# A change to a kernel

A Trainium2 kernel in Tile. Each change is traced through the code before it is run; then its result is given, and at the end why.

## The inputs

From the reference program:

~~~python
D_MODEL = 1024
BATCH = 1
SEQ = 512
DEPTH = 2
HEAD_DIM = 64
D_MIX = D_MODEL
N_HEADS_FOX = D_MIX // (2 * HEAD_DIM)
N_HEADS_DIL = D_MIX // (2 * HEAD_DIM)
D_FOX = N_HEADS_FOX * HEAD_DIM
D_DIL = N_HEADS_DIL * HEAD_DIM
N_IN = 4 * D_FOX + N_HEADS_FOX + 4 * D_DIL
PLE_DIM = 256
ROPE_THETA = 500000.0
ROPE_DIM = HEAD_DIM // 4
DILATED_PATTERNS = ((128, 1), (512, 4), (2048, 16))
BLOCK = 128
EPS = 1e-6
NEG = -1e30
FORGET_BIAS_INIT = 3.0
kernel_name = "fox_dilated_hybrid_heads"
_drawn_inputs = setup_inputs
def setup_inputs(seed: int = 0) -> dict:
    key = jax.random.key(seed)
    ks = jax.random.split(key, 12)
    f32 = jnp.float32
    x = jax.random.normal(ks[0], (BATCH, SEQ, D_MODEL), f32)
    p = jax.random.normal(ks[1], (DEPTH, BATCH, SEQ, PLE_DIM), f32)
    positions = jnp.broadcast_to(jnp.arange(SEQ, dtype=jnp.int32), (BATCH, SEQ))
    norm_g = 1.0 + 0.05 * jax.random.normal(ks[2], (DEPTH, D_MODEL), f32)
    w_in = jax.random.normal(ks[3], (DEPTH, D_MODEL, N_IN), f32) * D_MODEL ** -0.5
    b_f = FORGET_BIAS_INIT + 0.1 * jax.random.normal(ks[4], (DEPTH, N_HEADS_FOX), f32)
    qk_norm_g = 1.0 + 0.05 * jax.random.normal(ks[5], (DEPTH, 4, HEAD_DIM), f32)
    w_out = jax.random.normal(ks[6], (DEPTH, D_MIX, D_MODEL), f32) * D_MIX ** -0.5
    w_ple = jax.random.normal(ks[7], (DEPTH, PLE_DIM, D_MODEL), f32) * PLE_DIM ** -0.5
    ple_norm_g = 1.0 + 0.05 * jax.random.normal(ks[8], (DEPTH, D_MODEL), f32)
    w_ple_gate = jax.random.normal(ks[9], (DEPTH, D_MODEL, D_MODEL), f32) * D_MODEL ** -0.5
    return {"x": x, "p": p, "positions": positions, "norm_g": norm_g, "w_in": w_in,
            "b_f": b_f, "qk_norm_g": qk_norm_g, "w_out": w_out, "w_ple": w_ple,
            "ple_norm_g": ple_norm_g, "w_ple_gate": w_ple_gate}
def setup_inputs(seed=0):
    import zlib
    import numpy as np
    out = dict(_drawn_inputs(seed))
    spreads = {}
    factors = {'norm_g': 3.386, 'b_f': 57.072, 'qk_norm_g': 5.062, 'ple_norm_g': 15.858}
    for name, (base, spread) in spreads.items():
        noise = np.random.default_rng([zlib.crc32(name.encode()), seed]).standard_normal(out[name].shape)
        drawn = base * np.exp(spread * noise) if base else spread * noise
        out[name] = __import__('jax').numpy.asarray(drawn.astype(out[name].dtype))
    for name, factor in factors.items():
        out[name] = (out[name] * factor).astype(out[name].dtype)
    return out
~~~

## The kernel

This version passes the check below.

~~~python
import math
from contextlib import ExitStack
import numpy as np
import concourse.bass as bass
import concourse.tile as tile
from concourse import mybir
F32 = mybir.dt.float32
F32R = mybir.dt.float32r
I32 = mybir.dt.int32
AF = mybir.ActivationFunctionType
ALU = mybir.AluOpType
AX = mybir.AxisListType
PSUM = bass.MemoryType.PSUM
P = 128
S = 512
D = 1024
DEPTH = 2
NK = D // P
NT = S // P
NPAIR = 8
NDIL = 4
HD = 64
EPS = 1e-6
BIG = 1e30
QW = 384
QW0 = 392
SLOT = 3 * QW0
NSLOT = 5
NRAW = 3
WARM = 9
PZ = 2
ON_POOL = ()
C2S, C3A, C3B, CG = 5, 1, 7, 5
LATE = 0
PA, PB, PC = 0, 1, 2
HALF_PI = float(np.float32(math.pi / 2))
PI_SAFE = 3.1415925
def two_pi_parts():
    parts, rest = [], 2.0 * math.pi
    for _ in range(5):
        e = math.floor(math.log2(rest))
        q = 2.0 ** (e - 4)
        c = math.floor(rest / q) * q
        parts.append(c)
        rest -= c
    parts.append(float(np.float32(rest)))
    return parts
def constants():
    i = np.arange(P)[:, None]
    j = np.arange(P)[None, :]
    ident = (i == j).astype(np.float32)
    causal = np.where(j <= i, 0.0, BIG)
    blocks = []
    for b in (3, 2, 1, 0):
        dist = b * P + i - j
        c = (dist <= 128).astype(int) + (dist % 4 == 0) + (dist % 16 == 0)
        c = np.where(dist >= 0, c, 0)
        blocks.append(np.where(c > 0, -np.log(np.maximum(c, 1)), BIG))
    md = np.concatenate(blocks, axis=1)
    return np.ascontiguousarray(
        np.concatenate([ident, causal, md], axis=1).astype(np.float32))
NCST = 2 * P + S
INV_FREQ = (1.0, 0.1939227432012558, 0.03760603070259094, 0.007292664609849453,
            0.0014142135623842478, 0.00027424818836152554, 5.3182957344688475e-05,
            1.0313385246263351e-05)
class InOrder:
    def __init__(self, tc, eng):
        self.tc, self.eng = tc, eng
    def matmul(self, *a, **k):
        return self.tc.keep_in_program_order(self.eng.matmul(*a, **k))
    def transpose(self, *a, **k):
        return self.tc.keep_in_program_order(self.eng.transpose(*a, **k))
class Weights:
    def __init__(self, nc, wp, rp, specs):
        self.nc, self.wp, self.rp, self.specs = nc, wp, rp, specs
        self.n_dma = self.n_conv = 0
        self.raw = {}
        self.tiles = {}
        self.own = {}
        self.at = (0, 0)
        self.by_slice = 0
        self.slots = []
        self.freed = set()
    def load(self):
        i = self.n_dma
        if i >= len(self.specs) or i - self.n_conv >= NRAW:
            return False
        name, src = self.specs[i]
        n = src.shape[1] * src.shape[2]
        r = self.rp.tile([P, SLOT], F32, tag="raw", name="raw")
        self.nc.sync.dma_start(r[:, :n].rearrange("p (a b) -> p a b", a=src.shape[1]), src)
        self.raw[i] = (r, n)
        self.n_dma += 1
        return True
    def slice_load(self):
        i, k = self.at
        name, src = self.specs[i]
        m = src.shape[2]
        if k == 0:
            n = src.shape[1] * m
            self.raw[i] = (self.rp.tile([P, SLOT], F32, tag="raw", name="raw"), n)
            self.n_dma = i + 1
        self.nc.sync.dma_start(self.raw[i][0][:, k * m:(k + 1) * m], src[:, k, :])
        self.at = (i, k + 1) if k + 1 < src.shape[1] else (i + 1, 0)
    def slice_conv(self):
        i, k = self.n_conv, self.by_slice
        name, src = self.specs[i]
        a, m = src.shape[1:]
        n = a * m
        if k == 0:
            self.cur = self.slot(name, a, n)
        hi, lo = self.cur
        sl = slice(k * m, (k + 1) * m)
        self.split(hi[:, sl], lo[:, sl], self.raw[i][0][:, sl])
        self.by_slice += 1
        if self.by_slice == a:
            self.raw.pop(i)
            self.n_conv, self.by_slice = i + 1, 0
    def slot(self, name, a, n):
        hi = self.wp.tile([P, SLOT], F32R, tag="whi", name="whi")
        lo = self.wp.tile([P, SLOT], F32R, tag="wlo", name="wlo")
        self.tiles[name] = (hi[:, :n].rearrange("p (a b) -> p a b", a=a),
                            lo[:, :n].rearrange("p (a b) -> p a b", a=a))
        self.slots.append(name)
        return hi, lo
    def split(self, hi, lo, r):
        eng = self.nc.gpsimd if self.n_conv in ON_POOL else self.nc.vector
        if self.n_conv == 0 and self.by_slice < 2:
            self.first = self.nc.vector.tensor_copy(hi, r)
        else:
            self.nc.scalar.activation(hi, r, AF.Copy)
        self.lo = eng.tensor_tensor(lo, r, hi.bitcast(F32), op=ALU.subtract)
    def ready(self):
        if self.n_conv >= len(self.specs):
            return False
        if self.specs[self.n_conv][0] in self.own:
            return True
        i = len(self.slots) - NSLOT
        return i < 0 or self.slots[i] in self.freed
    def pump(self, count=1):
        for _ in range(count):
            if not self.ready():
                return
            self.conv()
    def conv(self):
        nc = self.nc
        i = self.n_conv
        while self.n_dma <= i:
            self.load()
        name, src = self.specs[i]
        r, n = self.raw.pop(i)
        a = src.shape[1]
        if name in self.own:
            for k, (hi, lo) in enumerate(zip(*self.own[name])):
                self.split(hi, lo, r[:, k * n // a:(k + 1) * n // a])
        else:
            hi, lo = self.slot(name, a, n)
            self.split(hi[:, :n], lo[:, :n], r[:, :n])
        self.n_conv += 1
        while self.load():
            pass
    def get(self, name):
        while name not in self.tiles:
            assert self.ready(), name
            self.conv()
        return self.tiles[name]
    def done(self, name):
        self.freed.add(name)
def trunk(tc, ap):
    nc = tc.nc
    V, A, G, T = nc.vector, nc.scalar, nc.gpsimd, InOrder(tc, nc.tensor)
    ctx = ExitStack()
    with ctx:
        cp = ctx.enter_context(tc.tile_pool(name="cp", bufs=1))
        wp = ctx.enter_context(tc.tile_pool(name="wp", bufs=NSLOT))
        rp = ctx.enter_context(tc.tile_pool(name="rp", bufs=NRAW))
        zp = ctx.enter_context(tc.tile_pool(name="zp", bufs=5))
        tp = ctx.enter_context(tc.tile_pool(name="tp", bufs=2))
        sp = ctx.enter_context(tc.tile_pool(name="sp", bufs=4))
        psA = ctx.enter_context(tc.tile_pool(name="psA", bufs=2, space=PSUM))
        psM = ctx.enter_context(tc.tile_pool(name="psM", bufs=2, space=PSUM))
        psS = ctx.enter_context(tc.tile_pool(name="psS", bufs=4, space=PSUM))
        dp = ctx.enter_context(tc.tile_pool(name="dp", bufs=1, space=bass.MemoryType.DRAM))
        def ptile(pool, tag):
            return pool.tile([P, S], F32, tag=tag, name=tag)
        def pair(pool, tag):
            return [ptile(pool, tag) for _ in range(2)]
        specs = []
        for l in range(DEPTH):
            for p in range(NPAIR):
                src = ap["wq0"][l] if p == 0 else ap["wq"][l, p - 1]
                for s, (k0, k1) in enumerate(((0, 3), (3, 6), (6, 8))):
                    specs.append((("q", l, p, s), src[:, k0:k1, :]))
                specs.append((("g", l, p), ap["wg"][l, p]))
            for d in range(NK):
                specs.append((("o", l, d), ap["wo"][l, d]))
            specs.append((("pt", l), ap["pT"][l]))
            for d in range(NK):
                if d % 4 == 0:
                    specs.append((("p", l, d // 4), ap["wple"][l, d // 4]))
                specs.append((("pg", l, d), ap["wpg"][l, d]))
        W = Weights(nc, wp, rp, specs)
        X = [cp.tile([P, NK, S], F32R, name=f"X{i}") for i in range(2)]
        Y = [cp.tile([P, NK, S], F32R, name=f"Y{i}") for i in range(2)]
        U = [cp.tile([P, S], F32, name=f"U{i}") for i in range(NK)]
        cst = cp.tile([P, NCST], F32, name="cst")
        ident = cst[:, 0:P]
        causal = cst[:, P:2 * P]
        mask_dil = cst[:, 2 * P:]
        tri = cp.tile([P, 4 * P], F32R, name="tri")
        lf = cp.tile([P, NT, 40], F32R, name="lf")
        invf = cp.tile([P, 8], F32, name="invf")
        gn = cp.tile([P, DEPTH, NK], F32, name="gn")
        gp = cp.tile([P, DEPTH, NK], F32, name="gp")
        gq = cp.tile([P, DEPTH, 4], F32, name="gq")
        gr = cp.tile([P, DEPTH, 2, 16], F32, name="gr")
        bf = cp.tile([P, DEPTH, 8], F32, name="bf")
        posi = cp.tile([P, NT], I32, name="posi")
        cosT = cp.tile([P, NT, 8], F32, name="cosT")
        sinT = cp.tile([P, NT, 8], F32, name="sinT")
        nsinT = cp.tile([P, NT, 8], F32, name="nsinT")
        Cg = cp.tile([P, NT, 4, 16], F32, name="Cg")
        Sg = cp.tile([P, NT, 4, 16], F32, name="Sg")
        mhalf = cp.tile([P, 1], F32, name="mhalf")
        ones1 = cp.tile([P, 1], F32, name="ones1")
        acc = cp.tile([P, S], F32, name="acc")
        Rh = cp.tile([P, S], F32, name="Rh")
        V2 = [cp.tile([P, NT, 2, P], F32R, name=f"V2{i}") for i in range(2)]
        QQ = [cp.tile([P, S], F32R, name=f"QQ{i}") for i in range(2)]
        KK = [cp.tile([P, S], F32R, name=f"KK{i}") for i in range(2)]
        MF = cp.tile([P, 20, P], F32, name="MF")
        PT = [cp.tile([P, 13, P], F32R, name=f"PT{i}") for i in range(2)]
        for l in range(DEPTH):
            W.own[("pt", l)] = (QQ, KK)
        fx = cp.tile([P, NT, 8], F32, name="fx")
        hs = dp.tile([NK, P, S], F32, name="hs")
        cd = dp.tile([8, S], F32, name="cd")
        ang = cp.tile([P, NT, 8], F32, name="ang")
        quarter = cp.tile([P, 1], F32, name="quarter")
        def rope_angles():
            pf = sp.tile([P, NT], F32, tag="pf", name="pf", bufs=1)
            G.tensor_copy(pf, posi)
            G.tensor_tensor(ang, pf[:, :, None].to_broadcast([P, NT, 8]),
                            invf[:, None, :].to_broadcast([P, NT, 8]), op=ALU.mult)
            magic = 1.5 * 2.0 ** 23
            two_pi = float(np.float32(2.0 * math.pi))
            kk, pr = sinT, cosT
            for parts in (two_pi_parts(), (two_pi, 2.0 * math.pi - two_pi)):
                G.tensor_scalar(kk, ang, 1.0 / (2.0 * math.pi), magic, op0=ALU.mult, op1=ALU.add)
                G.tensor_scalar(kk, kk, magic, 1.0, op0=ALU.subtract, op1=ALU.mult)
                for c in parts:
                    G.tensor_scalar(pr, kk, c, 1.0, op0=ALU.mult, op1=ALU.mult)
                    G.tensor_tensor(ang, ang, pr, op=ALU.subtract)
            G.tensor_scalar(ang, ang, PI_SAFE, -PI_SAFE, op0=ALU.min, op1=ALU.max)
            G.memset(quarter, HALF_PI)
        xs = ap["xT"]
        warm = QQ[0]
        V.memset(warm[:, :P].bitcast(F32), 0.0)
        V.memset(ones1, 0.0)
        wps = ptile(psM, "psM")
        A.activation(mhalf, ones1, AF.Exp)
        for i in range(WARM):
            T.matmul(wps, warm[:, :P], warm[:, None, :P].to_broadcast([P, NT, P]), start=True,
                     stop=True)
        A.dma_start(gn, ap["gn"])
        A.dma_start(posi, ap["pos"])
        for d in range(NK):
            nc.sync.dma_start(U[d], xs[d])
            if d < 6:
                W.slice_load()
        for i, v in enumerate(INV_FREQ):
            G.memset(invf[:, i:i + 1], v)
        rope_angles()
        V.memset(mhalf, -0.5)
        V.memset(ones1, 1.0)
        G.memset(tri[:, P:].bitcast(F32), 1.0)
        G.memset(lf.bitcast(F32), 0.0)
        def small_loads():
            for dst, name in ((cst, "cst"), (gp, "gp"), (gq, "gq")):
                nc.sync.dma_start(dst, ap[name])
            for l in range(DEPTH):
                a = ap["qkg"]
                nc.sync.dma_start(gr[:, l], bass.AP(tensor=a.tensor, offset=a.offset + (l * 4 + 2) * HD,
                                              ap=[[0, P], [HD, 2], [1, 16]]))
                a = ap["bf"]
                nc.sync.dma_start(bf[:, l], bass.AP(tensor=a.tensor, offset=a.offset + l * 8,
                                              ap=[[0, P], [1, 8]]))
        def scale_columns():
            V.scalar_tensor_tensor(tri[:, 0:P], causal, 1.0, ident, op0=ALU.min,
                                   op1=ALU.add)
            for l in range(DEPTH):
                for kind in (2, 3):
                    for b in (0, 64):
                        G.memset(gq[b:b + 16, l, kind:kind + 1], 1.0)
                for kind in (0, 2):
                    G.tensor_scalar(gq[:, l, kind:kind + 1], gq[:, l, kind:kind + 1], -0.125, 1.0,
                                    op0=ALU.mult, op1=ALU.mult)
        def rope_base(after):
            with tc.issue_after(after.ins):
                A.activation(sinT, ang, AF.Sin)
                A.activation(cosT, ang, AF.Abs)
                A.activation(cosT, cosT, AF.Sin, scale=-1.0, bias=quarter)
            V.tensor_scalar(nsinT, sinT, -1.0, None, op0=ALU.mult)
        def rope_tables(l):
            for kind in range(2):
                for half in range(2):
                    def out(tab):
                        return tab[:, :, kind * 2:kind * 2 + 2, half * 8:half * 8 + 8]
                    def b(t8):
                        return t8[:, :, None, :].to_broadcast([P, NT, 2, 8])
                    def g(h):
                        return gr[:, l, kind, h * 8:h * 8 + 8][:, None, None, :].to_broadcast(
                            [P, NT, 2, 8])
                    V.tensor_tensor(out(Cg), b(cosT), g(half), op=ALU.mult)
                    V.tensor_tensor(out(Sg), b(nsinT if half == 0 else sinT), g(1 - half),
                                    op=ALU.mult)
        last = {}
        def behind(*engines):
            st = ExitStack()
            for e in engines:
                st.enter_context(tc.issue_after(last[e].ins))
            return st
        def square_acc(h, d, E=V):
            if d == 0:
                A.activation(acc, h, AF.Square)
            else:
                sq = tp.tile([P, S], F32, tag="sqh", name="sqh")
                done = A.activation(sq, h, AF.Square)
                E.tensor_tensor(acc, acc, sq, op=ALU.add)
                return done
        def split_gh(dst, h, g, d):
            hi, lo = dst
            A.activation(hi[:, d], h, AF.Copy, scale=g)
            V.scalar_tensor_tensor(lo[:, d], h, g, hi[:, d].bitcast(F32), op0=ALU.mult,
                                   op1=ALU.subtract)
        def finish_stats(pool, tag):
            ps = ptile(pool, tag)
            for t in range(NT):
                T.matmul(ps[:, t:t + 1], acc[:, t * P:(t + 1) * P], ones1, start=True, stop=True)
            m = sp.tile([P, NT], F32, tag="m", name="m")
            r = sp.tile([P, NT], F32, tag="r", name="r")
            E = sp.tile([P, NT], F32, tag="E", name="E")
            rh = sp.tile([P, NT], F32, tag="rh", name="rh")
            V.tensor_scalar(m, ps[:, :NT], 1.0 / D, EPS, op0=ALU.mult, op1=ALU.add)
            G.tensor_tensor(r, m, mhalf.to_broadcast([P, NT]), op=ALU.pow)
            V.tensor_scalar(E, m, EPS, None, op0=ALU.mult)
            V.tensor_scalar(rh, r, 0.5, None, op0=ALU.mult)
            return r, E, rh
        def replicate(rh, pool, tag):
            ps = ptile(pool, tag)
            for t in range(NT):
                T.transpose(ps[:, t * P:(t + 1) * P], rh[:, t:t + 1].to_broadcast([P, P]), ident)
            A.activation(Rh, ps, AF.Copy)
        def mm3(out, lh, ll, rh_, rl, first, last):
            T.matmul(out, lh, rh_, start=first, stop=False)
            T.matmul(out, lh, rl, start=False, stop=False)
            T.matmul(out, ll, rh_, start=False, stop=last)
        def proj(l, p, t, u, ps, k0, k1):
            w = QW0 if p == 0 else QW
            for k in range(k0, k1):
                s, kk = min(k // 3, 2), k - 3 * min(k // 3, 2)
                wh, wl = W.get(("q", l, p, s))
                tk = slice(t * P, (t + 1) * P)
                mm3(ps[:, :w], u[0][:, k, tk], u[1][:, k, tk], wh[:, kk, :], wl[:, kk, :],
                    k == 0, k == NK - 1)
                if t == NT - 1 and k in (2, 5, 7):
                    W.done(("q", l, p, s))
        def evac_proj_a(l, p, t, ps, st):
            if p == 0:
                sq = U[t][:, :2 * P].rearrange("p (h d) -> p h d", h=4)
            else:
                sq = tp.tile([P, 4, HD], F32, tag="sq", name="sq", bufs=1)
            A.activation(sq, ps[:, :2 * P].rearrange("p (h d) -> p h d", h=4), AF.Square)
            ms = sp.tile([P, 4], F32, tag="ms", name="ms")
            V.tensor_reduce(ms, sq, axis=AX.X, op=ALU.add)
            V.tensor_scalar(ms, ms, 1.0 / HD, st["E"][:, t:t + 1], op0=ALU.mult, op1=ALU.add)
            f = sp.tile([P, 4], F32, tag="f", name="f")
            G.tensor_tensor(f, ms, mhalf.to_broadcast([P, 4]), op=ALU.pow)
            if p == 0:
                V.scalar_tensor_tensor(fx[:, t], ps[:, QW:QW0], st["r"][:, t:t + 1], bf[:, l],
                                       op0=ALU.mult, op1=ALU.add)
            v2 = V2[p % 2]
            vps = ps[:, 2 * P:QW].rearrange("p (h d) -> p h d", h=2)
            last["A"] = A.activation(v2[:, t, :, 0:HD], vps, AF.Copy, scale=st["r"][:, t:t + 1])
            V.scalar_tensor_tensor(v2[:, t, :, HD:P], vps, st["r"][:, t:t + 1],
                                   v2[:, t, :, 0:HD].bitcast(F32), op0=ALU.mult, op1=ALU.subtract)
            return f
        def evac_proj_b(l, p, t, ps, f):
            z = zp.tile([P, 4, HD], F32, tag="z", name="z")
            last["V"] = V.tensor_tensor(z, ps[:, :2 * P].rearrange("p (h d) -> p h d", h=4),
                                        f[:, :, None].to_broadcast([P, 4, HD]), op=ALU.mult)
            if p < NDIL:
                E = V if t == NT - 1 or p == 0 else G
                tm = sp.tile([P, 4, 16], F32, tag="tm", name="tm", bufs=1)
                E.tensor_tensor(tm[:, :, 0:8], z[:, :, 8:16], Sg[:, t, :, 0:8], op=ALU.mult)
                E.tensor_tensor(tm[:, :, 8:16], z[:, :, 0:8], Sg[:, t, :, 8:16], op=ALU.mult)
                E.tensor_tensor(z[:, :, 0:16], z[:, :, 0:16], Cg[:, t], op=ALU.mult)
                done = E.tensor_tensor(z[:, :, 0:16], z[:, :, 0:16], tm, op=ALU.add)
                if E is V:
                    last["V"] = done
            return z
        def gate_mm(l, p, u, ps, k0, k1):
            wh, wl = W.get(("g", l, p))
            for k in range(k0, k1):
                mm3(ps, wh[:, k, :], wl[:, k, :], u[0][:, k], u[1][:, k], k == 0, k == NK - 1)
            if k1 == NK:
                W.done(("g", l, p))
        def gate_evac(p, ps):
            gt = U[5 + p % 2]
            th = tp.tile([P, S], F32, tag="sqh", name="sqh")
            last["V"] = V.tensor_tensor(gt, ps, Rh, op=ALU.mult)
            return (lambda: A.activation(th, gt, AF.Tanh)), lambda: V.scalar_tensor_tensor(gt, th, 1.0, gt, op0=ALU.add, op1=ALU.mult)
        def log_forget(l):
            t = [sp.tile([P, NT, 8], F32, tag=f"lf{i}", name=f"lf{i}", bufs=1) for i in range(4)]
            y, w, lw, e = t
            V.tensor_scalar(y, fx, -1.0, None, op0=ALU.mult)
            V.tensor_tensor(y, y, fx, op=ALU.max)
            A.activation(y, y, AF.Exp, scale=-1.0)
            V.tensor_scalar(w, y, 1.0, None, op0=ALU.add)
            A.activation(lw, w, AF.Ln)
            V.tensor_scalar(e, w, 1.0, None, op0=ALU.subtract)
            V.tensor_tensor(e, y, e, op=ALU.subtract)
            V.reciprocal(w, w)
            V.tensor_tensor(e, e, w, op=ALU.mult)
            V.tensor_tensor(lw, lw, e, op=ALU.add)
            V.scalar_tensor_tensor(fx, fx, 0.0, lw, op0=ALU.min, op1=ALU.subtract)
            A.activation(lf[:, :, 0:8], fx, AF.Copy)
            V.tensor_tensor(lf[:, :, 32:40], fx, lf[:, :, 0:8].bitcast(F32), op=ALU.subtract)
        def cumulate():
            ps = ptile(psM, "psM")
            for t in range(NT):
                n = (NT - t) * P
                T.matmul(ps[0:40, S - n:], lf[:, t], tri[:, :n], start=(t == 0),
                         stop=(t == NT - 1))
            c = tp.tile([8, S], F32, tag="ob", name="c")
            A.activation(c, ps[32:40], AF.Copy)
            V.tensor_tensor(c, ps[0:8], c, op=ALU.add)
            nc.sync.dma_start(cd, c)
        HALF = (slice(0, 64), slice(64, P))
        def fox_mask(j, qt):
            x0 = 7 + 3 * qt if j == 0 else 12 - 4 * qt
            return MF[:, x0:x0 + qt + 1].rearrange("p a b -> p (a b)")
        def bias_rows(a):
            for qt in range(NT):
                for j in range(2):
                    h = 2 * (a - NDIL) + j
                    n = (qt + 1) * P
                    nc.sync.dma_start(fox_mask(j, qt), cd[h:h + 1, :n].to_broadcast([P, n]))
        def bias_causal():
            for x in (MF[:, 7:20:4], MF[:, 3:13:3]):
                last["V"] = V.tensor_tensor(x, x, causal[:, None, :].to_broadcast([P, NT, P]), op=ALU.add)
        def flip(dst, src):
            for h in range(2):
                T.transpose(dst[h], src[HALF[h]], ident[HALF[h], HALF[h]])
        def att_z(z):
            ps = pair(psM, "psM")
            for t in range(NT):
                for c in (0, 2):
                    o = (c // 2 * NT + t) * 64
                    flip([x[:, o:o + 64] for x in ps],
                         z[t][:, c:c + 2].rearrange("p h d -> p (h d)"))
            return ps
        def att_qk(l, a, ps):
            kinds = (2, 3) if a < NDIL else (0, 1)
            g = gq[:, l, kinds[0]:kinds[0] + 1]
            hi, lo = (x.rearrange("p (t h c) -> p h t c", h=2, t=NT) for x in QQ)
            for h in range(2):
                src = ps[h][:, :256].rearrange("p (t c) -> p t c", t=NT)
                A.activation(hi[:, h], src, AF.Copy, scale=g)
                V.scalar_tensor_tensor(lo[:, h], src, g, hi[:, h].bitcast(F32), op0=ALU.mult,
                                       op1=ALU.subtract)
            g = gq[:, l, kinds[1]:kinds[1] + 1]
            hi, lo = (x.rearrange("p (h c) -> p h c", h=2) for x in KK)
            for h in range(2):
                src = ps[h][:, 256:]
                A.activation(hi[:, h], src, AF.Copy, scale=g)
                V.scalar_tensor_tensor(lo[:, h], src, g, hi[:, h].bitcast(F32), op0=ALU.mult,
                                       op1=ALU.subtract)
        def keys(x, j, nt):
            return x.rearrange("p (h t c) -> p t h c", h=2, t=NT)[HALF[j], :nt]
        def pseg(j, qt):
            if qt == 3:
                return U[3 * j][:, :]
            if qt == 2:
                return U[3 * j + 1][:, :384]
            if qt == 1:
                return U[2][:, 256 * j:256 * j + 256]
            return U[3 * j + 1][:, 384:512]
        def att_s(a):
            fox = a >= NDIL
            b3, b2, pm = pair(psS, "psS"), pair(psS, "psS"), pair(psM, "psM")
            tiles = {}
            for qt in (3, 2, 1, 0):
                n = (qt + 1) * P
                for j in range(2):
                    tiles[(j, qt)] = (pm[j][:, 256:384], pm[j][:, :256], b2[j][:, :384], b3[j])[qt]
                for i, (x, y) in enumerate(((0, 0), (0, 1), (1, 0))):
                    for j in range(2):
                        T.matmul(tiles[(j, qt)], QQ[x][HALF[j], qt * P:(qt + 1) * P],
                                 keys(KK[y], j, qt + 1), start=i == 0, stop=i == 2)
            for qt in (3, 2, 1, 0):
                n = (qt + 1) * P
                for j in range(2):
                    seg = pseg(j, qt)
                    mx = sp.tile([P, 1], F32, tag="mx", name="mx", bufs=8)
                    sm = sp.tile([P, 1], F32, tag="sm", name="sm", bufs=8)
                    mask = fox_mask(j, qt) if fox else mask_dil[:, S - n:]
                    V.tensor_tensor_reduce(seg, tiles[(j, qt)][:, :n], mask, 1.0, 3e38,
                                           ALU.add, ALU.min, mx)
                    last["A"] = A.activation(seg, seg, AF.Exp, bias=mx, scale=-1.0,
                                             accum_out=sm)
                    last["V"] = V.reciprocal(sm, sm)
                    G.tensor_scalar(seg, seg, sm, 1.0, op0=ALU.mult, op1=ALU.mult)
        KOFF = (1, 5, 8, 10)
        def att_blocks():
            return [[pseg(j, qt)[:, kt * P:(kt + 1) * P] for kt in range(NT)
                     for qt in range(kt, NT)] for j in range(2)]
        def att_tp(banks):
            for j, blocks in enumerate(att_blocks()):
                for i in range(8):
                    flip([x[:, i * 64:i * 64 + 64] for x in banks[j]], blocks[i])
        def att_tp2(b0):
            for j, blocks in enumerate(att_blocks()):
                for i in range(2):
                    T.transpose(b0[:, (2 * j + i) * P:(2 * j + i + 1) * P], blocks[i + 8], ident)
        def halve(hi, lo, src):
            last["A"] = A.activation(hi, src, AF.Copy)
            last["V"] = V.tensor_tensor(lo, src, hi.bitcast(F32), op=ALU.subtract)
        def att_pt2(b0, j=None, pt=PT):
            jj = range(2) if j is None else range(j, j + 1)
            for x0, x1 in ((jj[0], jj[-1] + 1),):
                src = b0[:, 2 * P * x0:2 * P * x1].rearrange("p (a b) -> p a b", b=P)
                halve(*[x[:, 9 + 2 * x0:9 + 2 * x1] for x in pt], src)
        def att_pt(j, banks, pt=PT):
            for h in range(2):
                halve(*[x[:, 1:9, HALF[h]] for x in pt],
                      banks[j][h].rearrange("p (a c) -> p a c", a=8))
        def att_pv(a, j, pt=PT, pool=psS, tag="psS"):
            ps = ptile(pool, tag)
            v2 = V2[a % 2]
            for i in range(2):
                for kt in range(NT):
                    if kt < 2:
                        rhs = pt[i][:, KOFF[kt]:KOFF[kt] + NT - kt]
                    elif kt == 2:
                        rhs = pt[i][:, 8:10 + 2 * j:1 + 2 * j]
                    else:
                        rhs = pt[i][:, 10 + 2 * j]
                    T.matmul(ps[:, kt * P:], v2[:, kt, j], rhs, start=(kt == 0 and i == 0),
                             stop=(kt == NT - 1 and i == 1))
            b = slice(64 * j, 64 * j + 64)
            tm = tp.tile([HD, S], F32, tag="ob", name="ob")
            last["A"] = A.activation(tm, ps[64:128], AF.Copy)
            last["V"] = V.tensor_tensor(U[7][b], ps[0:64], tm, op=ALU.add)
        def att_o(a, dst):
            V.tensor_tensor(U[7], U[7], U[5 + a % 2], op=ALU.mult)
            last["A"] = A.activation(dst[0][:, a], U[7], AF.Copy)
            last["V"] = V.tensor_tensor(dst[1][:, a], U[7], dst[0][:, a].bitcast(F32),
                                        op=ALU.subtract)
        gh, oo = X, Y
        stats0 = None
        def four():
            return pair(psA, "psA") + pair(psM, "psM")
        first = four()
        for d in range(NK):
            if d == 0:
                W.slice_conv()
                with tc.issue_after(W.first.ins):
                    split_gh(gh, U[d], gn[:, 0, d:d + 1], d)
            else:
                split_gh(gh, U[d], gn[:, 0, d:d + 1], d)
                W.slice_conv()
            if d == 2:
                W.slice_load()
                W.slice_load()
                small_loads()
            tail = square_acc(U[d], d)
            if d == NK - 1:
                while W.load():
                    pass
                W.pump(PZ)
                stats0 = finish_stats(psS, "psS")
                rope_base(tail)
                rope_tables(0)
            if d < 3:
                wh, wl = (x[:, d * QW0:(d + 1) * QW0] for x in W.cur)
                for i in range(3):
                    for t in range(NT):
                        T.matmul(first[t][:, :QW0], gh[i % 2][:, d, t * P:(t + 1) * P],
                                 wl if i == 2 else wh, start=d == 0 and i == 0, stop=False)
            if d == 2:
                W.done(("q", 0, 0, 0))
            for t in range(NT if d > 2 else 0):
                proj(0, 0, t, gh, first[t], d, d + 1)
        for l in range(DEPTH):
            u = gh
            st = {}
            zs = {}
            cur = {}
            def pj(p, t, k0=0, k1=NK):
                if k0 == 0:
                    cur[t] = ptile(psA, "psA")
                proj(l, p, t, u, cur[t], k0, k1)
            def ev(p, t):
                f = evac_proj_a(l, p, t, cur[t], st)
                zs[(p, t)] = evac_proj_b(l, p, t, cur[t], f)
            dps = {}
            def part(d, k0, k1, ps=None):
                if k0 == 0:
                    dps[d] = ptile(psA, "psA") if ps is None else ps
                wh, wl = W.get(("o", l, d))
                for k in range(k0, k1):
                    mm3(dps[d], wh[:, k, :], wl[:, k, :], oo[0][:, k], oo[1][:, k], k == 0,
                        k == NK - 1)
                if k1 == NK:
                    W.done(("o", l, d))
            def zt(p):
                return [zs[(p, t)] for t in range(NT)]
            if l > 0:
                first = four()
                for t in (2, 3, 0, 1):
                    proj(l, 0, t, u, first[t], 0, NK - 1)
                stats0 = finish_stats(psS, "psS")
                for t in range(NT):
                    proj(l, 0, t, u, first[t], NK - 1, NK)
            st["r"], st["E"], rh = stats0
            W.pump(PA)
            W.pump(PB)
            fs = {}
            for t in range(NT + 1):
                if t < NT:
                    cur[t] = first[t]
                    fs[t] = evac_proj_a(l, 0, t, cur[t], st)
                if t > 0:
                    zs[(0, t - 1)] = evac_proj_b(l, 0, t - 1, cur[t - 1], fs[t - 1])
                if t == 1:
                    W.pump(PC)
            gps = ptile(psS, "psS")
            gate_mm(l, 0, u, gps, 0, NK)
            replicate(rh, psS, "psS")
            if l == 0:
                scale_columns()
            tanh, rest = gate_evac(0, gps)
            tanh()
            for p in range(1, NPAIR):
                a, b = p - 1, p - 2
                if p == 1:
                    pj(p, 0)
                    pj(p, 1)
                    with behind("A", "V"):
                        log_forget(l)
                    ev(p, 0)
                    with behind("V"):
                        rest()
                    att_qk(l, 0, att_z(zt(0)))
                    W.pump(2)
                else:
                    pj(p, 0, 0, 6)
                    att_pv(b, 0)
                    att_pt(1, tps)
                    pj(p, 0, 6, NK)
                    pj(p, 1, 0, 3)
                    att_pv(b, 1)
                    pj(p, 1, 3, NK)
                    ev(p, 0)
                    with behind("A", "V"):
                        W.pump()
                    att_o(b, oo)
                ev(p, 1)
                if p > 1:
                    with behind("A", "V"):
                        W.pump()
                if a >= NDIL:
                    with behind("V"):
                        bias_causal()
                pj(p, 2)
                ev(p, 2)
                att_s(a)
                if NDIL <= p < NPAIR and a >= NDIL:
                    bias_rows(p)
                pj(p, 3)
                ev(p, 3)
                if p == NDIL:
                    cumulate()
                    bias_rows(p)
                gps = ptile(psA, "psA")
                gate_mm(l, p, u, gps, 0, NK)
                with behind("A", "V"):
                    W.pump()
                tps = [pair(psS, "psS") for _ in range(2)]
                att_tp(tps)
                pqk = att_z(zt(p))
                tpb = ptile(psA, "psA")
                att_tp2(tpb)
                tanh, rest = gate_evac(p, gps)
                att_pt(0, tps)
                with behind("A"):
                    tanh()
                att_pt2(tpb)
                with behind("A", "V"):
                    W.pump()
                last["V"] = W.lo
                att_qk(l, p, pqk)
                with behind("V"):
                    rest()
            a, b = NPAIR - 1, NPAIR - 2
            part(0, 0, 5)
            att_pv(b, 0)
            att_pt(1, tps)
            with behind("A", "V"):
                W.pump()
            last["V"] = W.lo
            with behind("V"):
                bias_causal()
            part(0, 5, 6)
            part(1, 0, 3)
            att_pv(b, 1)
            part(1, 3, 5)
            att_o(b, oo)
            att_s(a)
            with behind("A", "V"):
                W.pump()
            PT1 = [x.rearrange("p k s -> p (k s)")[:, :13 * P].rearrange("p (a b) -> p a b", a=13)
                   for x in u]
            part(1, 5, 6)
            W.pump()
            part(0, 6, 7)
            part(1, 6, 7)
            part(2, 0, 5, ptile(psS, "psS"))
            W.pump()
            tps = [pair(psM, "psM"), pair(psS, "psS")]
            tpb = ptile(psS, "psS")
            att_tp(tps)
            att_tp2(tpb)
            part(2, 5, 7)
            att_pt(0, tps)
            att_pt2(tpb, 0)
            att_pt(1, tps, PT1)
            att_pt2(tpb, 1, PT1)
            att_pv(a, 0, PT, psM, "psM")
            att_pv(a, 1, PT1)
            W.pump()
            part(3, 0, 7, ptile(psS, "psS"))
            att_o(a, oo)
            src = xs if l == 0 else hs
            for d in range(NK):
                nc.sync.dma_start(U[d], src[d])
            pg = X if gh is X else Y
            for d in range(NK):
                part(d, 7 if d < 4 else 0, NK, ptile(psS, "psS") if d > 5 else None)
                V.tensor_tensor(U[d], U[d], dps[d], op=ALU.add)
                split_gh(pg, U[d], gp[:, l, d:d + 1], d)
                square_acc(U[d], d)
                W.pump()
            nxt = Y if gh is X else X
            gps = {}
            pps = {}
            def pgate(d, k0, k1, c=slice(0, S)):
                if d not in gps or c.start > 0:
                    gps[d] = ptile(psM, "psM") if d == 2 else ptile(psA, "psA")
                wh, wl = W.get(("pg", l, d))
                for k in range(k0, k1):
                    mm3(gps[d][:, c], wh[:, k, :], wl[:, k, :], pg[0][:, k, c], pg[1][:, k, c],
                        k == 0, k == NK - 1)
                if k1 == NK and c.stop == S:
                    W.done(("pg", l, d))
            def gated_a(d, c):
                th = tp.tile([P, S], F32, tag="sqh", name="sqh")
                last["V"] = V.tensor_tensor(th[:, c], gps[d][:, c], Rh[:, c], op=ALU.mult)
                A.activation(th[:, c], th[:, c], AF.Tanh)
                return th
            def gated_b(d, c, th):
                V.scalar_tensor_tensor(th[:, c], th[:, c], 1.0, pps[d][:, c], op0=ALU.add,
                                       op1=ALU.mult)
                V.scalar_tensor_tensor(U[d][:, c], th[:, c], 0.5, U[d][:, c], op0=ALU.mult,
                                       op1=ALU.add)
            def gated(d, c):
                gated_b(d, c, gated_a(d, c))
            def ple(d, n=slice(0, S)):
                pps[d] = ptile(psS, "psS")
                wh, wl = W.get(("p", l, d // 4))
                for k in range(2):
                    c = slice((d % 4) * P, (d % 4 + 1) * P)
                    mm3(pps[d][:, n], wh[:, k, c], wl[:, k, c], QQ[k][:, n], KK[k][:, n], k == 0,
                        k == 1)
                if d % 4 == 3 and n.stop == S:
                    W.done(("p", l, d // 4))
            for d in range(NK):
                if d == 0:
                    ple(0)
                    pgate(0, 0, NK - 1)
                    ple(1)
                    pgate(1, 0, NK - 1)
                    pgate(0, NK - 1, NK)
                    _, _, rh = finish_stats(psM, "psM")
                    pgate(1, NK - 1, NK)
                    ple(2)
                    replicate(rh, psM, "psM")
                    ple(3)
                elif d > 1:
                    end = l == DEPTH - 1 and d == NK - 1
                    if d > 3 and not end:
                        ple(d)
                    if not end:
                        pgate(d, 0, NK)
                if l < DEPTH - 1:
                    gated(d, slice(0, S))
                    nc.sync.dma_start(hs[d], U[d])
                    split_gh(nxt, U[d], gn[:, l + 1, d:d + 1], d)
                    square_acc(U[d], d)
                elif d < NK - 1:
                    gated(d, slice(0, S))
                    nc.sync.dma_start(ap["out"][d], U[d])
                else:
                    halves = (slice(0, 256), slice(256, S))
                    ths = []
                    for c in halves:
                        pgate(d, 0, NK, c)
                        ths.append(gated_a(d, c))
                    for c, th in zip(halves, ths):
                        ple(d, c)
                        gated_b(d, c, th)
                        nc.sync.dma_start(ap["out"][d][:, c], U[d][:, c])
                with behind(*("V" if d == 0 else "")):
                    W.pump()
                if d == 2 and l + 1 < DEPTH:
                    with behind("V"):
                        rope_tables(l + 1)
            gh, oo = nxt, pg
def layout(inputs):
    f = {k: np.asarray(v) for k, v in inputs.items()}
    c = np.ascontiguousarray
    w = f["w_in"].reshape(DEPTH, NK, P, -1)
    w = w.transpose(0, 2, 1, 3)
    offs = {"q": (0, 2056), "k": (512, 2568), "v": (1024, 3080), "g": (1536, 3592)}
    def cols(kind, p):
        o = offs[kind][1] + p * P if p < NDIL else offs[kind][0] + (p - NDIL) * P
        return w[..., o:o + P]
    wq = [np.concatenate([cols("q", p), cols("k", p), cols("v", p)], axis=-1) for p in range(NPAIR)]
    wq0 = np.concatenate([wq[0], w[..., 2048:2056]], axis=-1)
    def tiles(a):
        L, K, N = a.shape
        return c(a.reshape(L, K // P, P, N // P, P).transpose(0, 3, 2, 1, 4))
    g = f["qk_norm_g"]
    return {
        "xT": c(f["x"].reshape(S, D).T.reshape(NK, P, S)),
        "pT": c(f["p"].reshape(DEPTH, S, 2, P).transpose(0, 3, 2, 1)),
        "pos": c(f["positions"].reshape(NT, P).T),
        "gn": c(f["norm_g"].reshape(DEPTH, NK, P).transpose(2, 0, 1)),
        "gp": c(f["ple_norm_g"].reshape(DEPTH, NK, P).transpose(2, 0, 1)),
        "gq": c(np.concatenate([g, g], axis=-1).transpose(2, 0, 1)),
        "qkg": c(g),
        "bf": c(f["b_f"]),
        "wq0": c(wq0),
        "wq": c(np.stack(wq[1:], axis=1)),
        "wg": c(np.stack([cols("g", p) for p in range(NPAIR)], axis=1)),
        "wo": tiles(np.concatenate([f["w_out"][:, 512:], f["w_out"][:, :512]], axis=1)),
        "wpg": tiles(f["w_ple_gate"]),
        "wple": c(f["w_ple"].reshape(DEPTH, 2, P, 2, 512).transpose(0, 3, 2, 1, 4)),
        "cst": constants(),
    }
def kernel(**inputs):
    import concourse.bacc as _bacc
    import concourse.tile as _tile
    from concourse import mybir as _mybir
    from concourse.bass_utils import run_bass_kernel_spmd as _run
    nc = _bacc.Bacc("TRN2", target_bir_lowering=False, num_devices=1)
    arrays, ap = {}, {}
    for name, a in layout(inputs).items():
        arrays[f"in_{name}_dram"] = a
        ap[name] = nc.dram_tensor(f"in_{name}_dram", a.shape, _mybir.dt.from_np(a.dtype),
                                  kind="ExternalInput").ap()
    ap["out"] = nc.dram_tensor("out_0_dram", (NK, P, S), F32, kind="ExternalOutput").ap()
    with _tile.TileContext(nc) as tc:
        trunk(tc, ap)
    r = _run(nc, [arrays], core_ids=[0])
    got = r.results[0]["out_0_dram"]
    return np.ascontiguousarray(got.reshape(D, S).T).reshape(1, S, D)
~~~

## The check

Each version is built for the chip and then run in the instruction-level simulator with its race detector on. The run must end, and the outputs must be finite and agree with the reference within bounds. A version can fail by a data race, a semaphore race, a deadlock, NaN or inf, wrong values, a read of memory that it has not written, or a refusal by the build. The simulator fills memory that was never written with NaN and refuses most reads of bytes that still belong to an earlier tile. Tile gives a tile its slot at its first write; tiles of one tag take their slots in the order in which the code first writes them, while other ready work may be reordered; a deadlock over slots is found when the kernel is built.

## Change 1, to the kernel above

~~~diff
--- before.py
+++ after.py
@@ -452,13 +452,30 @@
         def flip(dst, src):
             for h in range(2):
                 T.transpose(dst[h], src[HALF[h]], ident[HALF[h], HALF[h]])
-        def att_z(z):
+        def flip_all(blocks, b0):
+            rest = [(b0[:, n * P:(n + 1) * P], x[i + 8])
+                    for n, (x, i) in enumerate((x, i) for x in att_blocks() for i in range(2))]
+            order = [[], []]
+            for h in range(2):
+                a = [(d[h], s) for d, s in blocks]
+                b = [(d[:, 64 * h:64 * h + 64], s) for d, s in rest]
+                order[h] = a[:3] + b + a[3:] if h else a + b
+            for both in zip(*order):
+                for h, (d, s) in enumerate(both):
+                    T.transpose(d, s[HALF[h]], ident[HALF[h], HALF[h]])
+        def att_z(z, b0=None):
             ps = pair(psM, "psM")
+            blocks = []
             for t in range(NT):
                 for c in (0, 2):
                     o = (c // 2 * NT + t) * 64
-                    flip([x[:, o:o + 64] for x in ps],
-                         z[t][:, c:c + 2].rearrange("p h d -> p (h d)"))
+                    blocks.append(([x[:, o:o + 64] for x in ps],
+                                   z[t][:, c:c + 2].rearrange("p h d -> p (h d)")))
+            if b0 is not None:
+                flip_all(blocks, b0)
+            else:
+                for d, s in blocks:
+                    flip(d, s)
             return ps
         def att_qk(l, a, ps):
             kinds = (2, 3) if a < NDIL else (0, 1)
@@ -515,14 +532,15 @@
         def att_blocks():
             return [[pseg(j, qt)[:, kt * P:(kt + 1) * P] for kt in range(NT)
                      for qt in range(kt, NT)] for j in range(2)]
-        def att_tp(banks):
+        def att_tp(banks, b0=None):
             for j, blocks in enumerate(att_blocks()):
-                for i in range(8):
-                    flip([x[:, i * 64:i * 64 + 64] for x in banks[j]], blocks[i])
-        def att_tp2(b0):
-            for j, blocks in enumerate(att_blocks()):
-                for i in range(2):
-                    T.transpose(b0[:, (2 * j + i) * P:(2 * j + i + 1) * P], blocks[i + 8], ident)
+                todo = [([x[:, i * 64:i * 64 + 64] for x in banks[j]], blocks[i])
+                        for i in range(8)]
+                if j == 1 and b0 is not None:
+                    flip_all(todo, b0)
+                else:
+                    for d, s in todo:
+                        flip(d, s)
         def halve(hi, lo, src):
             last["A"] = A.activation(hi, src, AF.Copy)
             last["V"] = V.tensor_tensor(lo, src, hi.bitcast(F32), op=ALU.subtract)
@@ -689,9 +707,8 @@
                     W.pump()
                 tps = [pair(psS, "psS") for _ in range(2)]
                 att_tp(tps)
-                pqk = att_z(zt(p))
                 tpb = ptile(psA, "psA")
-                att_tp2(tpb)
+                pqk = att_z(zt(p), tpb)
                 tanh, rest = gate_evac(p, gps)
                 att_pt(0, tps)
                 with behind("A"):
@@ -730,8 +747,7 @@
             W.pump()
             tps = [pair(psM, "psM"), pair(psS, "psS")]
             tpb = ptile(psS, "psS")
-            att_tp(tps)
-            att_tp2(tpb)
+            att_tp(tps, tpb)
             part(2, 5, 7)
             att_pt(0, tps)
             att_pt2(tpb, 0)
~~~

### Trace

**Step 1. The hunks.**
- Hunk 1 adds `flip_all(blocks, b0)`: 64-row PE transposes into the pair tiles `d[h]` and into `b0`. `att_z` gains `b0` and collects its eight blocks (tiles `psM`).
- Hunk 2 gives `att_tp` the argument `b0`, used for `j == 1`, and removes `att_tp2` (four full 128×128 transposes into `b0`).
- Hunk 3, pair loop: `tpb` (tag `psA`) is created before `att_z`, which now fills it.
- Hunk 4, layer tail: `att_tp(tps, tpb)` fills `tpb` (tag `psS`) among the writes to `tps[1]` (tag `psS`).

**Step 2. Contents of `b0`.** The generator yields n=0: (head 0, i=0), n=1: (0, 1), n=2: (1, 0), n=3: (1, 1). So n = 2j+i and the source is `x[i + 8]`, the old mapping. For half h the output is `d[:, 64 * h:64 * h + 64]`, of shape [128, 64], from `s[HALF[h]]`, of shape [64, 128]. Source rows 64h to 64h+63 land in columns n·128+64h onward, which is the layout of the full transpose. Eight writes cover columns 0 to 511, so `att_pt2` reads only written bytes. The inner names `a` and `b` are local to `flip_all`. `att_blocks` is defined later but resolved at call time. The operands are SBUF fp32 sources (`U`, `z`), the `ident` slice on the same partitions, and an fp32 PSUM output, all legal for TensorE. The values are unchanged if the writes are ordered.

**Step 3. Issue order in `flip_all`.** Both lists have 12 entries: `order[0] = a + b`, `order[1] = a[:3] + b + a[3:]`. R0 is the row tile at partitions 0 to 63, R1 the one at 64 to 127.

| index | R0 writes | R1 writes |
|---|---|---|
| 0–2 | `d[0]`, blocks 0–2 | `d[1]`, blocks 0–2 |
| 3–6 | `d[0]`, blocks 3–6 | `b0`, columns 64, 192, 320, 448 |
| 7 | `d[0]`, block 7 | `d[1]`, block 3 |
| 8–11 | `b0`, columns 0, 128, 256, 384 | `d[1]`, blocks 4–7 |

No two adjacent instructions share a bank. The last R1 write to `b0` (index 6) and the first R0 write to `b0` (index 8) have two transposes between them: R0 and R1 of index 7.

**Step 4. Are R1 and R0 kept apart in `b0`'s bank?** `b0` is a [128, 512] fp32 tile: 2048 bytes per partition, one bank. Each write names all 128 output partitions, so both row tiles touch all four quadrants of that bank. The Trainium skill, "PSUM — Partial Sum Buffer", states that different row tiles may not access one bank at the same time, that software has to synchronize them, and that two such writes into one bank × quadrant raise the collision error or give silently wrong sums. Disjoint columns do not help.

What separates them here? The lines are `T.transpose(d, s[HALF[h]], ident[HALF[h], HALF[h]])` and `keep_in_program_order`, which fixes the queue order. Tile gives two TensorE instructions queue order only, with no semaphore, which is not enough across row tiles. The Trainium skill, "TensorE: Matmul & The Clock Gate", states that matmuls start and end in program order but that those on distinct row groups run concurrently, starting a few nanoseconds apart. That order of ends does not say that the index-6 R1 write has ended before the index-8 R0 write starts.

Does an incidental wait fall between them? The index-7 and index-8 instructions read sources written by VectorE or GpSimd. A wait on those engines concerns their work, not the completion of the index-6 transpose. `d[0]`, `d[1]` and `b0` all got their slots by index 3, so no release wait falls at 7 or 8.

Do the two index-7 transposes act as a fence? One could argue that R1 at index 7 follows R1 at index 6 on the same rows, and that R0 at index 8 starts after it. That bounds the input streaming on those rows; whether the earlier PSUM writes have landed by then, the Trainium skill does not say. The spacing is a timing margin, not a synchronization. Before the change, `flip` sent each row tile to its own tile (`dst[h]`) and `att_tp2` used the full 128 rows. The change is the first place where two row tiles write one PSUM tile. This is a bank conflict that nothing orders, first met at l=0, p=1 in `att_z(zt(p), tpb)`.

**Step 5. Slots in the pair loop.** `psA` has 2 slots. In trip p the order of first writes is `cur[3]`, `gps`, `tpb`. `tpb` needs the slot of `cur[3]`, whose readers in `ev(p, 3)` depend on nothing later in the TensorE queue. `psM` has 2 slots: `pm` from `att_s(a)`, at p=4 also the `cumulate` tile, then the `att_z` pair. Their readers are the `tensor_tensor_reduce` ops and the copy of `c`, all fed by earlier matmuls. `tpb` is now first written after six `att_z` transposes instead of sixteen, with the same order inside each tag. No cycle arises at p=1, p=4 or p=7.

**Step 6. Slots in the tail.** `psS` has 4 slots. The order of first writes is `b3` pair, `b2` pair, `dps[2]`, `tps[1][0]` (index 0, R0), `tps[1][1]` (index 0, R1), `tpb` (index 3, R1). That matches the order of the `ptile` calls. Live together are `dps[2]`, the pair and `tpb`: 4 of 4. The later tile of `att_pv(a, 1, PT1)` waits for one of them, released by `att_pt(1, …)` or `att_pt2`, which depend only on these transposes. The slots suffice, and the conflict of step 4 recurs in this `tpb`.

**Step 7. Source reads and removed waits.** Blocks 8 and 9 are (kt=2, qt=3) and (kt=3, qt=3), that is `pseg(j, 3)[:, 256:384]` and `[:, 384:512]` in `U[0]` and `U[3]`. `att_s(a)` writes them, finishing with `G.tensor_scalar(seg, seg, sm, …)`, before these reads in program order, and Tile tracks that dependency. The next writers (the next `att_s`, in the following trip or in the layer tail, or `dma_start(U[d], src[d])`) come after the reads and are tracked too. The waits that went with `att_tp2` are regenerated for the new readers. At p=1 the call `att_z(zt(0))` has no `b0` and keeps the old path.

**Step 8. Forecast.** Layout, coverage, slot order and cross-engine dependencies all close. One fault stays: `b0` is written by both row tiles with only queue order and two transposes between them, on every schedule. Whether the builder refuses this before the run is not visible in the printed lines, so the verdict rests on the conflict itself. A pass remains possible if the detector counts the intervening same-row transposes as ordering. The version is expected to fail with a PSUM bank conflict on `tpb`.

Verdict before the run: it fails with a data race (chance of passing: 30 in 100).

### Result

The version failed with a data race.

~~~text
PsumBankConflict: PSUM bank conflict (core 0): PE WRITE(psA_898) and the earlier PE WRITE(psA_898) both use PSUM bank 1, partitions 0-31, and nothing orders them: the earlier instruction is PE instruction #343 and engine PE is only synchronized with PE instructions through #273. PSUM collision: two Tensor Engine matmuls from different row tiles (stationary operands at SBUF partitions 64 and 0, tiling mode 64x128) write the same PSUM bank quadrant (partitions 0-127 and 0-127) without ordering. The PE array runs different row tiles of one tiling mode concurrently; on trn2 this is NRT error 1004 (PSUM_COLLISION) at 4 or more fp32 columns per matmul and silently wrong sums at 1-2 columns.
Prior Instruction I-914 :  PE Matmult out=[dt.float32@psA_898_set+448:[[512, 128], [1, 64]]] in=[dt.float32@cst_96_set+49216:[[768, 64], [1, 64]], dt.float32@U3_91_set+33152:[[512, 64], [1, 128]]] start_tensor_calc=True stop_tensor_calc=True is_transpose=True tile_size=(64, 128) tile_position=(64, 0) 
Current Instruction I-917 :  PE Matmult out=[dt.float32@psA_898_set:[[512, 128], [1, 64]]] in=[dt.float32@cst_96_set:[[768, 64], [1, 64]], dt.float32@U0_88_set+256:[[512, 64], [1, 128]]] start_tensor_calc=True stop_tensor_calc=True is_transpose=True tile_size=(64, 128) tile_position=(0, 0) 
~~~

## Trying a fix

Step 4 found this fault. In `psA_898`, I-914 is the R1 write at column 448, index 6; I-917 is the R0 write at column 0, index 8. PE is synchronized only through #273, before #343. Each row tile needs its own bank, in the layer tail too.

~~~diff
--- before.py
+++ after.py
@@ -454,10 +454,10 @@
                 T.transpose(dst[h], src[HALF[h]], ident[HALF[h], HALF[h]])
         def flip_all(blocks, b0):
-            rest = [(b0[:, n * P:(n + 1) * P], x[i + 8])
+            rest = [([y[:, n * HD:(n + 1) * HD] for y in b0], x[i + 8])
                     for n, (x, i) in enumerate((x, i) for x in att_blocks() for i in range(2))]
             order = [[], []]
             for h in range(2):
                 a = [(d[h], s) for d, s in blocks]
-                b = [(d[:, 64 * h:64 * h + 64], s) for d, s in rest]
+                b = [(d[h], s) for d, s in rest]
                 order[h] = a[:3] + b + a[3:] if h else a + b
             for both in zip(*order):
@@ -542,4 +542,6 @@
                     for d, s in todo:
                         flip(d, s)
+                    if b0 is not None:
+                        att_pt(0, banks)
         def halve(hi, lo, src):
             last["A"] = A.activation(hi, src, AF.Copy)
@@ -548,6 +550,7 @@
             jj = range(2) if j is None else range(j, j + 1)
             for x0, x1 in ((jj[0], jj[-1] + 1),):
-                src = b0[:, 2 * P * x0:2 * P * x1].rearrange("p (a b) -> p a b", b=P)
-                halve(*[x[:, 9 + 2 * x0:9 + 2 * x1] for x in pt], src)
+                for h in range(2):
+                    src = b0[h][:, P * x0:P * x1].rearrange("p (a b) -> p a b", b=HD)
+                    halve(*[x[:, 9 + 2 * x0:9 + 2 * x1, HALF[h]] for x in pt], src)
         def att_pt(j, banks, pt=PT):
             for h in range(2):
@@ -708,7 +711,7 @@
                 tps = [pair(psS, "psS") for _ in range(2)]
                 att_tp(tps)
-                tpb = ptile(psA, "psA")
+                tpb = pair(psA, "psA")
+                tanh, rest = gate_evac(p, gps)
                 pqk = att_z(zt(p), tpb)
-                tanh, rest = gate_evac(p, gps)
                 att_pt(0, tps)
                 with behind("A"):
@@ -747,8 +750,7 @@
             W.pump()
             tps = [pair(psM, "psM"), pair(psS, "psS")]
-            tpb = ptile(psS, "psS")
+            tpb = [ptile(psM, "psM"), ptile(psS, "psS")]
             att_tp(tps, tpb)
             part(2, 5, 7)
-            att_pt(0, tps)
             att_pt2(tpb, 0)
             att_pt(1, tps, PT1)
~~~

Each row tile now writes its own bank. In the pair loop the second `psA` tile takes the slot of `gps`, read by `gate_evac` beforehand; in the tail the R0 tile takes a `psM` slot of `tps[0]`, read by `att_pt(0, banks)` beforehand. Pool totals stay at eight banks, and every release rests on earlier code. The risks are a slot cycle missed here or a slip in the 64-column layout of `att_pt2`; both look small. Chance of passing: 85 in 100.

The patched version passed the check.

The patched version passed, which confirms that a separate bank for each row tile satisfies the check; it was not run on a chip. The patch cures the fault. It gives up overlap: the lower-half writes into `tpb` wait for `gate_evac` or `att_pt(0, banks)`, and both `psA` slots stay held until `att_pt2`, which now calls `halve` twice. The tail hunks were not tested alone. The printed code shows no other place to mend.

## Why change 1 failed

Different row tiles of one tiling mode must not write one PSUM bank quadrant without synchronization; the message and the Trainium skill, "PSUM — Partial Sum Buffer", agree. `keep_in_program_order` gives queue order only. An overlap on a chip gives error 1004 at 64 columns; whether two intervening transposes prevent it is not run.

The trace in hindsight. The forecast was right, and step 4 decided it; step 3's columns hold. One count is false: step 5 has `tpb` first written after six `att_z` transposes, but index 3 issues its lower-half transpose into `d[0]` before the upper-half one into `b0`, so it is seven; the order inside each tag and the verdict do not change. The result settles two doubts of step 8: the builder did not refuse the kernel, and the detector did not count the index-7 transposes as ordering. The `psA` tile places the failure in the pair loop; p=1 of l=0 is likely, as the message does not name the trip. The conflict of step 6 in the tail `tpb` was never reported by a run; the patched version separates the banks there too. Two lists of the trace are short. In step 5 the add `V.tensor_tensor(c, ps[0:8], c, op=ALU.add)` also reads the `cumulate` tile. In step 6 `att_pt(1, …)` and `att_pt2` do not depend only on these transposes: they also wait for the earlier readers of the `PT` and `PT1` bytes that they overwrite. All of these come earlier in the code, so the slots still suffice.

To carry over. When TensorE instructions use different row tiles, as after a full 128-row transpose or matmul is split into halves, check whether they write the same PSUM bank and 32-partition quadrant. If they do, in one tiling mode, give each row tile its own PSUM tile or look for a semaphore chain or an explicit drain between the last write of one row tile and the first of the other, since queue order and a few instructions of spacing are not synchronization.
